# A change to a kernel

A Trainium2 kernel in raw Bass. Each change is traced through the code before it is run; then its result is given, and at the end why.

## The inputs

From the reference program:

~~~python
D_MODEL = 2048
BATCH = 1
SEQ = 256
DEPTH = 1
N_META = 16
D_MIX = D_MODEL
D_SC = D_MIX // 2
D_CF = D_MIX - D_SC
SC_WIDTH = 3
CF_WIDTH = 31
D_IN = 3 * D_SC + 2 * D_CF
D_FF = 5632
FFN_RES_SCALE = 0.5
EPS = 1e-6
kernel_name = "hymba_parallel_shortconv_conformer_macaron"
_drawn_inputs = setup_inputs
def setup_inputs(seed: int = 0) -> dict:
    key = jax.random.key(seed)
    ks = jax.random.split(key, 24)
    f32 = jnp.float32
    nrm = lambda k, shape, scale: (jax.random.normal(k, shape, f32) * scale).astype(f32)
    gain = lambda k, shape: 1.0 + 0.05 * jax.random.normal(k, shape, f32)
    L = DEPTH
    return {
        "x": jax.random.normal(ks[0], (BATCH, SEQ, D_MODEL), f32),
        "meta_tokens": nrm(ks[1], (N_META, D_MODEL), 1.0),
        "ffn1_norm": gain(ks[2], (L, D_MODEL)),
        "ffn1_w_gate": nrm(ks[3], (L, D_MODEL, D_FF), D_MODEL ** -0.5),
        "ffn1_w_up": nrm(ks[4], (L, D_MODEL, D_FF), D_MODEL ** -0.5),
        "ffn1_w_down": nrm(ks[5], (L, D_FF, D_MODEL), D_FF ** -0.5),
        "mix_norm": gain(ks[6], (L, D_MODEL)),
        "w_in": nrm(ks[7], (L, D_MODEL, D_IN), D_MODEL ** -0.5),
        "b_in": nrm(ks[8], (L, D_IN), 0.02),
        "conv_sc_w": nrm(ks[9], (L, SC_WIDTH, D_SC), SC_WIDTH ** -0.5),
        "conv_cf_w": nrm(ks[10], (L, CF_WIDTH, D_CF), CF_WIDTH ** -0.5),
        "conv_cf_b": nrm(ks[11], (L, D_CF), 0.02),
        "ln_cf_g": gain(ks[12], (L, D_CF)),
        "ln_cf_b": nrm(ks[13], (L, D_CF), 0.02),
        "w_out": nrm(ks[14], (L, D_MIX, D_MODEL), D_MIX ** -0.5),
        "ffn2_norm": gain(ks[15], (L, D_MODEL)),
        "ffn2_w_gate": nrm(ks[16], (L, D_MODEL, D_FF), D_MODEL ** -0.5),
        "ffn2_w_up": nrm(ks[17], (L, D_MODEL, D_FF), D_MODEL ** -0.5),
        "ffn2_w_down": nrm(ks[18], (L, D_FF, D_MODEL), D_FF ** -0.5),
        "final_norm": gain(ks[19], (D_MODEL,)),
    }
def setup_inputs(seed=0):
    import zlib
    import numpy as np
    out = dict(_drawn_inputs(seed))
    spreads = {}
    factors = {'b_in': 2.828, 'conv_cf_b': 4.561, 'ln_cf_g': 2.959, 'ln_cf_b': 8.0, 'ffn2_norm': 3.503}
    for name, (base, spread) in spreads.items():
        noise = np.random.default_rng([zlib.crc32(name.encode()), seed]).standard_normal(out[name].shape)
        drawn = base * np.exp(spread * noise) if base else spread * noise
        out[name] = __import__('jax').numpy.asarray(drawn.astype(out[name].dtype))
    for name, factor in factors.items():
        out[name] = (out[name] * factor).astype(out[name].dtype)
    return out
~~~

## The kernel

This version passes the check below. Parts that the changes do not touch are left out, as marked.

~~~python
from contextlib import ExitStack
import concourse.bass as bass
from concourse import mybir
ALU = mybir.AluOpType
ACT = mybir.ActivationFunctionType
F32 = mybir.dt.float32
F32R = mybir.dt.float32r
P = 128
EPS = 1e-6
BLOCK = 1024
RING = 4
BANK = 512
SET = 4
def build(nc, x, meta_tokens, ffn1_norm, ffn1_w_gate, ffn1_w_up, ffn1_w_down, mix_norm, w_in, b_in,
          conv_sc_w, conv_cf_w, conv_cf_b, ln_cf_g, ln_cf_b, w_out,
          ffn2_norm, ffn2_w_gate, ffn2_w_up, ffn2_w_down, final_norm, out):
    D = x.shape[2]
    SEQ = x.shape[1]
    META = meta_tokens.shape[0]
    T = META + SEQ
    FF = ffn1_w_gate.shape[2]
    KD = D // P
    KF = FF // P
    DS = conv_sc_w.shape[2]
    KS = DS // P
    SCW = conv_sc_w.shape[1]
    CFW = conv_cf_w.shape[1]
    PAD = CFW - 1 - META
    HALVES = SEQ // P
    ALL = slice(0, T)
    KEPT = slice(META, T)
    G_FF = KF // 2
    G_D = KD // SET
    G_MIX = KS // 2
    G_B = KS // SET
    N_GU = 2 * KD // 4
    N_DOWN = KF // 2
    N_B = KD // 2
    N_OUT = KS // 2
# ... lines 40 to 49 left out
    before = {b[0]: a[0] for a, b in zip(sizes, sizes[1:])}
    with ExitStack() as ctx:
        def sb(name, shape, dt=F32):
            return ctx.enter_context(nc.sbuf_tensor(name, shape, dt))
        def sem(name):
            return ctx.enter_context(nc.semaphore(name))
        ps = ctx.enter_context(nc.psum_tensor("ps", [P, 2 * SET, BANK], F32))
# ... lines 57 to 59 left out
        a_at = nc.sbuf_base - 4 * 2 * KF * T
        raw = [sb(f"raw{i}", [P, BLOCK]) for i in range(RING)]
        w_hi = [sb(f"w_hi{i}", [P, BLOCK], F32R) for i in range(RING)]
        w_lo = [sb(f"w_lo{i}", [P, BLOCK], F32R) for i in range(RING)]
        res = sb("res", [P, KD, T])
        t1 = sb("t1", [P, 2, T])
        t2 = sb("t2", [P, 2, T])
        rstd = sb("rstd", [P, T])
        sq_sum = sb("sq_sum", [P, T])
        sq = sb("sq", [P, 2, T])
        step = sb("step", [P, 3, T])
        par = sb("par", [P, 4, P])
        gain1 = sb("gain1", [P, KD])
        ident = sb("ident", [P, P])
        ones = sb("ones", [P, P])
        ident2 = sb("ident2", [P, P])
        tok = sb("tok", [P, 4, HALVES])
        tok_sums = sb("tok_sums", [P, HALVES, G_D])
        def at(name, offset, shape, dt=F32):
            return nc.alloc_sbuf_tensor_at(name, shape, dt, offset=offset)
        x_hi = at("x_hi", x_at, [P, KD, T], F32R)
        x_lo = at("x_lo", x_at + 4 * KD * T, [P, KD, T], F32R)
# ... lines 82 to 84 left out
        a_hi = at("a_hi", a_at, [P, KF, T], F32R)
        a_lo = at("a_lo", a_at + 4 * KF * T, [P, KF, T], F32R)
        x_tok = at("x_tok", a_at, [P, HALVES, D])
        m_tok = at("m_tok", a_at + 4 * HALVES * D, [P, D])
        par_rows = at("par_rows", a_at + 4 * (HALVES + 1) * D, [P, 4, P])
        gain_rows = at("gain_rows", a_at + 4 * (HALVES + 1) * D + 16 * P, [KD, P])
        tile_bytes = 4 * SEQ
# ... lines 92 to 102 left out
        PRODUCTS = 6
# ... lines 104 to 109 left out
        for name, _, n in rows0:
# ... lines 111 to 113 left out
        n_rows = [used + SCW * KS, b_in.shape[1] // P, P, CFW * KS - P]
        def param(name, i):
            if name == "ffn1":
                return gain1[:, i:i + 1]
            return par[:, 0, row0[name] + i:row0[name] + i + 1]
        def bias_in(i):
            return par[:, 1, i:i + 1]
        def cf_tap(k, c):
            row = k * KS + c
            return par[:, 2 + row // P, row % P:row % P + 1]
        raw_loaded = [sem(f"raw_loaded{i}") for i in range(RING)]
        hi_ready = sem("hi_ready")
        lo_ready = sem("lo_ready")
        block_used = sem("block_used")
        emptied = sem("emptied")
        gain_loaded, gain_turned, gain_ready = sem("gain_loaded"), sem("gain_turned"), sem("gain_ready")
        par_loaded, x_loaded = sem("par_loaded"), [sem(f"x_loaded{i}") for i in range(5)]
        ones_set, ident_zero, ident_set = sem("ones_set"), sem("ident_zero"), sem("ident_set")
        par_turned, par_ready, x_turned = sem("par_turned"), sem("par_ready"), sem("x_turned")
        gain_of = {"start": "ffn1", "down1": "mix", "out_cf": "ffn2"}
        xhi_ready, xlo_ready, sq_ready, sum_ready, stats_done, var_ready, sd_ready, newton = (
            {n: sem(f"{what}_{n}") for n in gain_of}
            for what in ("xhi_ready", "xlo_ready", "sq_ready", "sum_ready", "stats_done", "var_ready",
                         "sd_ready", "newton"))
        silu_ready, prod_ready, ahi_ready, alo_ready = (
            {n: sem(f"{what}_{n}") for n in ("gu1", "gu2")}
# ... lines 140 to 155 left out
        def before_block(phase, g, i):
            return block0[phase] + i + n_blocks[phase] * g
        def slot(phase, g, i):
            return (n_blocks[phase] * g + i) % RING if isinstance(g, int) else i % RING
        def turn(phase, g, i):
            if isinstance(g, int):
                return (block0[phase] + n_blocks[phase] * g + i) // RING
            return (block0[phase] + i) // RING + n_blocks[phase] // RING * g
        def banks_before(phase, g):
            return KD + SET * group0[phase] + SET * g
        def previous(phase, g):
            if not isinstance(g, int) or g > 0:
                return phase, g - 1
            return (before[phase], n_groups[before[phase]] - 1) if phase in before else ("", 0)
        def over_all_but_two(engine, phase, body):
            n = n_groups[phase]
            body(0, 0)
            body(1, 1)
            if n > SET:
                with engine.Fori(2, n, 2) as g:
                    body(g, 0)
                    body(g + 1, 1)
            else:
                for g in range(2, n):
                    body(g, g % 2)
        def over_groups(engine, phase, body):
            n = n_groups[phase]
            body(0, 0)
            if n > SET:
                with engine.Fori(1, n - 1, 2) as g:
                    body(g, 1)
                    body(g + 1, 0)
            else:
                for g in range(1, n - 1):
                    body(g, g % 2)
            if n > 1:
                body(n - 1, 1)
        NEAR = SEQ + -(-(SCW - 1) // 4) * 4
        width = {"gu1": T, "down1": T, "ag": T, "cv": NEAR, "b": SEQ, "out_sc": SEQ, "out_cf": SEQ,
                 "gu2": SEQ, "down2": SEQ}
        def tokens(phase):
            return slice(T - width[phase], T)
        STEPS = CFW - 1
# ... lines 199 to 207 left out
        def steps_after(phase, b):
            if phase not in spread or b >= len(spread[phase]):
                return []
            q = first_step[phase] + sum(spread[phase][:b])
            return [(*divmod(i, STEPS), i) for i in range(q, min(q + spread[phase][b], STEPS * KS // 2))]
        out_pieces = [slice(g * BANK, (g + 1) * BANK) for g in range(G_D)]
        start_squares = [buffer[:, j, :] for buffer in (sq, t1, t2) for j in range(2)]
        block = ctx.enter_context(nc.Block())
        @block.sync
        def _(sp):
            def load_x(i):
                cols = slice(i * (D // 4), (i + 1) * (D // 4))
                sp.dma_start(x_tok[:, :, cols],
                             x[0, :, cols].rearrange("(h p) d -> p h d", p=P)).then_inc(x_loaded[i], 16)
            def load(phase, g, i, src, n):
                ahead, s = before_block(phase, g, i), slot(phase, g, i)
                if not isinstance(ahead, int) or ahead >= RING:
                    sp.wait_ge(lo_ready, ahead - (RING - 1))
                sp.dma_start(raw[s][:, :].rearrange("p (c n) -> p c n", n=n), src).then_inc(raw_loaded[s], 16)
            def paired(phase, wa, wb, col_a, col_b):
                rows = [w.rearrange("(q c p) n -> q p c n", c=4, p=P) for w in (wa, wb)]
                def body(g, parity):
                    for i in range(n_blocks[phase]):
                        if phase == "gu1" and isinstance(g, int) and g == 0 and i < 4:
                            load_x(i)
                        src = rows[i % 2][i // 2, :, :, bass.ds(g * 256 + (col_a, col_b)[i % 2], 256)]
                        load(phase, g, i, src, 256)
                over_groups(sp, phase, body)
            def single(phase, w, first_row):
                rows = w.rearrange("(k c p) n -> k p c n", c=2, p=P)
                def body(g, parity):
                    for i in range(n_blocks[phase]):
                        load(phase, g, i, rows[first_row // (2 * P) + i, :, :, bass.ds(g * 512, 512)], 512)
                        if phase == "down2" and g == 0 and i == RING:
                            sp.wait_ge(block_used, block0["down2"])
                            sp.dma_start(gain_tok[:, :], final_norm.unsqueeze(0).broadcast_to([P, D])
                                         ).then_inc(gain_spread, 16)
                over_groups(sp, phase, body)
            paired("gu1", ffn1_w_gate[0], ffn1_w_up[0], 0, 0)
            single("down1", ffn1_w_down[0], 0)
            paired("ag", w_in[0], w_in[0], 3 * DS, 4 * DS)
            paired("cv", w_in[0], w_in[0], DS, 2 * DS)
            single("b", w_in[0], 0)
            single("out_sc", w_out[0], 0)
            single("out_cf", w_out[0], DS)
            paired("gu2", ffn2_w_gate[0], ffn2_w_up[0], 0, 0)
            single("down2", ffn2_w_down[0], 0)
            for i, cols in enumerate(out_pieces):
                sp.wait_ge(o_scaled_s, i + 1)
                sp.dma_start(out[0, 0:P, cols], o_tok[:, 0, cols]).then_inc(stored, 16)
                sp.wait_ge(o_scaled_v, i + 1)
                sp.dma_start(out[0, P:2 * P, cols], o_tok[:, 1, cols]).then_inc(stored, 16)
            sp.wait_ge(stored, 32 * len(out_pieces))
        @block.gpsimd
        def _(pool):
            pool.memset(ident[:, :], 0.0).then_inc(ident_zero, 1)
            pool.wait_ge(ident_zero, 1)
            pool.affine_select(out=ident[:, :], in_=ident[:, :], compare_op=ALU.not_equal, fill=1.0, base=0,
                               pattern=[[-1, P]], channel_multiplier=1).then_inc(ident_set, 1)
            pool.memset(ident2[:, :], 0.0).then_inc(ident_zero, 1)
            pool.wait_ge(ident_zero, 2)
            pool.affine_select(out=ident2[:, :], in_=ident2[:, :], compare_op=ALU.not_equal, fill=2.0, base=0,
                               pattern=[[-1, P]], channel_multiplier=1).then_inc(ident_set, 1)
            for name, src, n in rows0:
                pool.dma_start(par_rows[row0[name]:row0[name] + n, 0, :],
                               src.rearrange("(r p) -> r p", p=P)).then_inc(par_loaded, 16)
            pool.dma_start(par_rows[row0["sc_w"]:n_rows[0], 0, :],
                           conv_sc_w[0].rearrange("k (c p) -> (k c) p", p=P)).then_inc(par_loaded, 16)
            pool.dma_start(par_rows[0:n_rows[1], 1, :],
                           b_in[0].rearrange("(r p) -> r p", p=P)).then_inc(par_loaded, 16)
            taps = conv_cf_w[0].rearrange("k (c p) -> (k c) p", p=P)
            pool.dma_start(par_rows[0:P, 2, :], taps[0:P, :]).then_inc(par_loaded, 16)
            pool.dma_start(par_rows[0:n_rows[3], 3, :], taps[P:P + n_rows[3], :]).then_inc(par_loaded, 16)
            pool.wait_ge(sq_ready["start"], 1)
            pool.tensor_copy(sq_sum[:, :], start_squares[0]).then_inc(sum_ready["start"], 1)
            for t in range(1, KD):
                pool.wait_ge(sq_ready["start"], t + 1)
                pool.wait_ge(sum_ready["start"], t)
                pool.tensor_tensor(sq_sum[:, :], sq_sum[:, :], start_squares[t % len(start_squares)],
                                   ALU.add).then_inc(sum_ready["start"], 1)
        @block.tensor
        def _(pe):
            def turn_x(c, bank):
                cols = slice(c * P, (c + 1) * P)
                pe.transpose(ps[:, bank, 0:META], m_tok[0:META, cols], ident[0:META, 0:META])
                for h in range(HALVES):
                    m = pe.transpose(ps[:, bank, META + h * P:META + (h + 1) * P], x_tok[:, h, cols], ident[:, :])
                m.then_inc(x_turned, 1)
            def start_between(i):
                if i == 1:
                    pe.wait_ge(par_loaded, 16 * (len(rows0) + 4))
                    pe.wait_ge(emptied, 5)
                    for s in range(4):
                        pe.transpose(ps[:, 4, s * P:s * P + n_rows[s]], par_rows[0:n_rows[s], s, :],
                                     ident[0:n_rows[s], 0:n_rows[s]]).then_inc(par_turned, 1)
                    for c in (8, 9, 10, 11):
                        if c == 8:
                            pe.wait_ge(x_loaded[2], 16)
                        if c == 11:
                            pe.wait_ge(par_ready, 4)
                        else:
                            pe.wait_ge(emptied, c - 2)
                        turn_x(c, 4 + (c - 7) % 4)
                if i == 3:
                    pe.wait_ge(x_loaded[3], 16)
                    for c in (12, 13, 14, 15):
                        pe.wait_ge(emptied, c - 3)
                        turn_x(c, 4 + (c - 7) % 4)
            pe.wait_ge(ident_set, 1)
            pe.wait_ge(gain_loaded, 16)
            pe.transpose(ps[:, 7, 0:KD], gain_rows[:, :], ident[0:KD, 0:KD]).then_inc(gain_turned, 1)
            pe.wait_ge(x_loaded[4], 16)
            for c in range(8):
                if c % 4 == 0:
                    pe.wait_ge(x_loaded[c // 4], 16)
                if c == 7:
                    pe.wait_ge(gain_ready, 1)
                turn_x(c, c)
            def product(bank, n, w_high, w_low, act_high, act_low, first, last):
                dst = ps[:, bank, 0:n]
                pe.matmul(dst, w_high, act_high, start=first, stop=False)
                pe.matmul(dst, w_high, act_low, start=False, stop=False)
                return pe.matmul(dst, w_low, act_high, start=False, stop=last)
            def start_group(phase, g):
                if phase == "gu1" and isinstance(g, int) and g == 0:
                    pe.wait_ge(emptied, SET)
                else:
                    pe.wait_ge(emptied, banks_before(phase, g) - SET)
            def start_block(phase, g, i):
                pe.wait_ge(lo_ready, before_block(phase, g, i) + 1)
            def square_sums(norm, phase):
                pe.wait_ge(sum_ready[norm], KD)
                pe.matmul(ps[:, 7, 0:width[phase]], ones[:, :], sq_sum[:, tokens(phase)],
                          start=True, stop=True).then_inc(stats_done[norm], 1)
            def paired(phase, norm):
                toks = tokens(phase)
                def body(g, parity):
                    first_group = isinstance(g, int) and g == 0
                    start_group(phase, g)
                    if norm and isinstance(g, int) and g == 1:
                        pe.wait_ge(var_ready[norm], 1)
                    for i in range(n_blocks[phase]):
                        s = slot(phase, g, i)
                        start_block(phase, g, i)
                        for j in range(2):
                            for c in range(4):
                                k = 4 * (i // 2) + c
                                if norm and first_group and i % 2 == 0 and j == 0:
                                    pe.wait_ge(xlo_ready[norm], k + 1)
                                cols = slice(c * 256 + j * P, c * 256 + (j + 1) * P)
                                m = product(SET * parity + 2 * (i % 2) + j, width[phase],
                                            w_hi[s][:, cols], w_lo[s][:, cols],
                                            x_hi[:, k, toks], x_lo[:, k, toks], k == 0, k == KD - 1)
                        m.then_inc(block_used, 1)
                        if norm and first_group and i == (6 if norm == "start" else 3):
                            square_sums(norm, phase)
                        if norm == "start" and first_group:
                            start_between(i)
                over_groups(pe, phase, body)
            def single_group(phase, g, parity, high, low, first_k, toks, n_k, ready, per_block, extra=None):
                start_group(phase, g)
                for i in range(n_blocks[phase]):
                    s = slot(phase, g, i) if isinstance(g, int) else (n_blocks[phase] * parity + i) % RING
                    start_block(phase, g, i)
                    if ready is not None and isinstance(g, int) and g == 0:
                        pe.wait_ge(ready, per_block(i))
                    for j in range(SET):
                        for c in range(2):
                            k = 2 * i + c
                            cols = slice(c * 512 + j * P, c * 512 + (j + 1) * P)
                            m = product(SET * parity + j, width[phase], w_hi[s][:, cols], w_lo[s][:, cols],
                                        high[:, first_k + k, toks], low[:, first_k + k, toks],
                                        k == 0, k == n_k - 1)
                    m.then_inc(block_used, 1)
                    if extra:
                        extra(n_blocks[phase] * g + i)
# ... lines 384 to 408 left out
            def layernorm_sums(b):
                if b == 6:
                    pe.wait_ge(ln_added, KS)
                    pe.wait_ge(emptied, banks_before("out_sc", 1))
                    pe.matmul(ps[:, 0, SEQ:2 * SEQ], ones[:, :], ln_sum[:, :],
                              start=True, stop=True).then_inc(ln_mean_done, 1)
                if b == 10:
                    pe.wait_ge(ln_var_sum, 1)
                    pe.wait_ge(emptied, banks_before("out_sc", 2))
                    pe.matmul(ps[:, SET, SEQ:2 * SEQ], ones[:, :], ln_sum[:, :],
                              start=True, stop=True).then_inc(ln_var_done, 1)
                if b == 7:
                    pe.wait_ge(ln_mu_set, 1)
                if b == 11:
                    pe.wait_ge(ln_var, 1)
            pe.wait_ge(ones_set, 1)
            paired("gu1", "start")
            for g in range(G_D):
                single_group("down1", g, g % 2, a_hi, a_lo, 0, ALL, KF, alo_ready["gu1"], lambda i: i + 1)
# ... lines 428 to 437 left out
            paired("gu2", "out_cf")
            pe.wait_ge(ident_set, 2)
            for g in range(G_D):
                last_group(g)
        @block.scalar
        def _(act):
            act.dma_start(gain_rows[0:KD, :], ffn1_norm[0].rearrange("(r p) -> r p", p=P)).then_inc(gain_loaded, 16)
            act.dma_start(m_tok[0:META, :], meta_tokens).then_inc(x_loaded[4], 16)
            def high(phase, g, i):
                s = slot(phase, g, i)
                act.wait_ge(raw_loaded[s], 16 * turn(phase, g, i) + 16)
                ahead = before_block(phase, g, i)
                if not isinstance(ahead, int) or ahead >= RING:
                    act.wait_ge(block_used, ahead - (RING - 1))
                act.activation(w_hi[s][:, :], raw[s][:, :], ACT.Copy).then_inc(hi_ready, 1)
            def operand(phase, norm, t):
                toks = tokens(phase)
                act.wait_ge(emptied, t + 1 if norm == "start" else banks_before(norm, 0) + t + 1)
                dst = x_hi[:, t, toks]
                act.activation(dst, res[:, t, toks], ACT.Copy,
                               scale=param(gain_of[norm], t)).then_inc(xhi_ready[norm], 1)
            def square(phase, norm, t):
                toks = tokens(phase)
                if t >= 2:
                    act.wait_ge(sum_ready[norm], t - 1)
                act.activation(sq[:, t % 2, toks], res[:, t, toks], ACT.Square).then_inc(sq_ready[norm], 1)
            def token_squares(g, h):
                act.activation(sq_tok[:, h, :], ps[:, HALVES * g + h, :], ACT.Square, scale=0.5,
                               accum_out=tok_sums[:, h, g:g + 1]).then_inc(sums_set, 1)
            def root(norm, phase):
                act.wait_ge(var_ready[norm], 1)
                act.activation(step[:, 1, tokens(phase)], step[:, 0, tokens(phase)],
                               ACT.Sqrt).then_inc(sd_ready[norm], 1)
# ... lines 471 to 534 left out
            def layernorm(b):
# ... lines 536 to 542 left out
                if b in (15, 16):
                    half = slice(SET * (b - 15), SET * (b - 14))
                    act.wait_ge(normed, b - 14)
                    for c in range(half.start, half.stop):
                        act.activation(y_f[:, c, :], zc[:, c, :], ACT.Silu, scale=param("ln_g", c),
                                       bias=param("ln_b", c)).then_inc(ycf_ready, 1)
                    act.wait_ge(ycf_ready, half.stop)
                    act.activation(y_hi[:, KS + half.start:KS + half.stop, :], y_f[:, half, :],
                                   ACT.Copy).then_inc(ycf_hi, 1)
            act.wait_ge(gain_turned, 1)
            act.activation(gain1[:, :], ps[:, 7, 0:KD], ACT.Copy).then_inc(gain_ready, 1)
            act.wait_ge(gain_ready, 1)
            for q in range(4):
                high("gu1", 0, 2 * q)
                for t in range(4 * q, 4 * q + 4):
                    operand("gu1", "start", t)
                high("gu1", 0, 2 * q + 1)
                for t in range(4 * q, 4 * q + 4):
                    if t >= len(start_squares):
                        act.wait_ge(sum_ready["start"], t - len(start_squares) + 1)
                    act.activation(start_squares[t % len(start_squares)], res[:, t, :],
                                   ACT.Square).then_inc(sq_ready["start"], 1)
                if q == 1:
                    act.wait_ge(par_turned, 4)
                    for s in range(4):
                        act.activation(par[:, s, 0:n_rows[s]], ps[:, 4, s * P:s * P + n_rows[s]],
                                       ACT.Copy).then_inc(par_ready, 1)
            act.wait_ge(par_ready, 4)
            def phase_blocks(phase, norm=None, between=None):
                def body(g, parity):
                    for i in range(n_blocks[phase]):
                        if not (phase == "gu1" and isinstance(g, int) and g == 0):
                            high(phase, g, i)
                        if i in (3, 4, 5):
                            finish(phase, *previous(phase, g), i - 3)
                        if norm and isinstance(g, int) and g == 1 and i == 1:
                            root(norm, phase)
                        if phase in spread:
                            conv_products(phase, n_blocks[phase] * g + i)
                        if between:
                            between(n_blocks[phase] * g + i)
                over_all_but_two(act, phase, body)
# ... lines 585 to 606 left out
        def _(dve):
            dve.memset(ones[:, :], 1.0).then_inc(ones_set, 1)
            def low(phase, g, i):
                s = slot(phase, g, i)
                dve.wait_ge(hi_ready, before_block(phase, g, i) + 1)
                dve.tensor_tensor(w_lo[s][:, :], raw[s][:, :], w_hi[s][:, :].bitcast(F32),
                                  ALU.subtract).then_inc(lo_ready, 1)
            def operand(phase, norm, t):
                toks = tokens(phase)
                dve.wait_ge(xhi_ready[norm], t + 1)
                dve.scalar_tensor_tensor(x_lo[:, t, toks], res[:, t, toks], param(gain_of[norm], t),
                                         x_hi[:, t, toks].bitcast(F32), ALU.mult,
                                         ALU.subtract).then_inc(xlo_ready[norm], 1)
            def add_square(phase, norm, t):
                toks = tokens(phase)
                dve.wait_ge(sq_ready[norm], t + 1)
                if t == 0:
                    dve.tensor_copy(sq_sum[:, toks], sq[:, 0, toks]).then_inc(sum_ready[norm], 1)
                else:
                    dve.wait_ge(sum_ready[norm], t)
                    dve.tensor_tensor(sq_sum[:, toks], sq_sum[:, toks], sq[:, t % 2, toks],
                                      ALU.add).then_inc(sum_ready[norm], 1)
            def inverse_root(dst, var, sd, y, q, sd_done, steps):
                dve.wait_ge(sd_done, 1)
                dve.reciprocal(y, sd).then_inc(steps, 1)
                dve.wait_ge(steps, 1)
                dve.tensor_tensor(q, var, y, ALU.mult).then_inc(steps, 1)
                dve.wait_ge(steps, 2)
                dve.tensor_tensor(q, q, y, ALU.mult).then_inc(steps, 1)
                dve.wait_ge(steps, 3)
                dve.tensor_scalar(q, q, -0.5, 1.5, ALU.mult, ALU.add).then_inc(steps, 1)
                dve.wait_ge(steps, 4)
                dve.tensor_tensor(dst, q, y, ALU.mult).then_inc(steps, 1)
                dve.wait_ge(steps, 5)
            def over_two(row, w, n=2):
                return row.unsqueeze(1).broadcast_to([P, n, w])
# ... lines 643 to 725 left out
            def token_gain(g, h):
                if g == 0 and h == 0:
                    dve.wait_ge(gain_spread, 16)
                dve.wait_ge(sums_set, HALVES * g + h + 1)
                cols = slice(BANK * g, BANK * (g + 1))
                dve.scalar_tensor_tensor(o_tok[:, h, cols], ps[:, HALVES * g + h, :], 0.5, gain_tok[:, cols],
                                         ALU.mult, ALU.mult).then_inc(tok_read, 1)
# ... lines 733 to 758 left out
            def layernorm(b):
# ... lines 760 to 777 left out
                if b in (13, 14):
                    half = slice(SET * (b - 13), SET * (b - 12))
                    dve.tensor_tensor(zc[:, half, :], zc[:, half, :], over_two(ln_rstd[:, :], SEQ, SET),
                                      ALU.mult).then_inc(normed, 1)
                if b in (15, 16):
                    half = slice(SET * (b - 15), SET * (b - 14))
                    dve.wait_ge(ycf_hi, b - 14)
                    dve.tensor_tensor(y_lo[:, KS + half.start:KS + half.stop, :], y_f[:, half, :],
                                      y_hi[:, KS + half.start:KS + half.stop, :].bitcast(F32),
                                      ALU.subtract).then_inc(ycf_lo, 1)
            for q in range(4):
                for t in range(4 * q, 4 * q + 4):
                    dve.wait_ge(x_turned, t + 1)
                    bank = t if t < 8 else 4 + (t - 7) % 4
                    dve.tensor_copy(res[:, t, :], ps[:, bank, 0:T]).then_inc(emptied, 1)
                low("gu1", 0, 2 * q)
                for t in range(4 * q, 4 * q + 4):
                    operand("gu1", "start", t)
                low("gu1", 0, 2 * q + 1)
            parity_of = [0]
            def phase_blocks(phase, norm=None, between=None):
                def body(g, parity):
                    parity_of[0] = 1 - parity
                    for i in range(n_blocks[phase]):
                        if not (phase == "gu1" and isinstance(g, int) and g == 0):
                            low(phase, g, i)
                        if i in (2, 3, 4):
                            finish(*previous(phase, g), i - 2)
                        if norm and isinstance(g, int) and g == 0 and i == 7:
                            toks = tokens(phase)
                            dve.wait_ge(stats_done[norm], 1)
                            dve.tensor_scalar(step[:, 0, toks], ps[:, 7, 0:width[phase]], 1.0 / D, EPS,
                                              ALU.mult, ALU.add).then_inc(var_ready[norm], 1)
                        if norm and isinstance(g, int) and g == 1 and i == 1:
                            toks = tokens(phase)
                            inverse_root(rstd[:, toks], step[:, 0, toks], step[:, 1, toks], sq[:, 0, toks],
                                         step[:, 2, toks], sd_ready[norm], newton[norm])
                        if between:
                            between(n_blocks[phase] * g + i)
                return body
            def run(phase, norm=None, between=None):
                over_all_but_two(dve, phase, phase_blocks(phase, norm, between))
            run("gu1", "start")
            run("down1")
            def ag_between(b):
                if b == 4:
                    dve.memset(z[:, :, 0:PAD], 0.0).then_inc(pad_set, 1)
                conv_adds("ag", b)
            def out_between(b):
                conv_adds("out_sc", b)
                layernorm(b)
# ... lines 829 to 849 left out
_INS = ["x", "meta_tokens", "ffn1_norm", "ffn1_w_gate", "ffn1_w_up", "ffn1_w_down", "mix_norm", "w_in",
        "b_in", "conv_sc_w", "conv_cf_w", "conv_cf_b", "ln_cf_g", "ln_cf_b", "w_out",
        "ffn2_norm", "ffn2_w_gate", "ffn2_w_up", "ffn2_w_down", "final_norm"]
def kernel(**inputs):
# ... lines 854 to 858 left out
    for name in _INS:
        a = np.ascontiguousarray(inputs[name])
        arrays[f"in_{name}"] = a
        args.append(nc.dram_tensor(f"in_{name}", a.shape, mybir.dt.from_np(a.dtype), kind="ExternalInput").ap())
    out = nc.dram_tensor("out_y", inputs["x"].shape, F32, kind="ExternalOutput").ap()
# ... lines 864 to 866 left out
~~~

## The check

Each version is built for the chip and then run in the instruction-level simulator with its race detector on. The run must end, and the outputs must be finite and agree with the reference within bounds. A version can fail by a data race, a semaphore race, a deadlock, NaN or inf, wrong values, a read of memory that it has not written, or a refusal by the build. The simulator fills memory that was never written with NaN and refuses most reads of bytes that still belong to an earlier tile. The race detector takes semaphore waits and drains, with what follows from them, as order. Queue order serves between TensorE's matmuls and transposes, except in the row-tile case below; on another engine it does not order a compute instruction's write after an earlier compute instruction's read, whatever the distance. It also counts as data races, when nothing orders them, two engines on one PSUM bank and 32-partition quadrant, reads included; two matmuls from different row tiles of one tiling mode into one bank and quadrant; and two Pool instructions in which different Q7 cores both read or both write the same 16 partitions, the cores being counted from each operand's start partition. A wait on an engine's compute instruction covers its earlier compute instructions. Most reads of SBUF or PSUM bytes last written under another tensor's name are refused, padding included.

## Change 1, to the kernel above

~~~diff
--- before.py
+++ after.py
@@ -62,8 +62,8 @@
         w_hi = [sb(f"w_hi{i}", [P, BLOCK], F32R) for i in range(RING)]
         w_lo = [sb(f"w_lo{i}", [P, BLOCK], F32R) for i in range(RING)]
         res = sb("res", [P, KD, T])
-        t1 = sb("t1", [P, 2, T])
-        t2 = sb("t2", [P, 2, T])
+        t12 = sb("t12", [P, 4, T])
+        t1, t2 = t12[:, 0:2, :], t12[:, 2:4, :]
         rstd = sb("rstd", [P, T])
         sq_sum = sb("sq_sum", [P, T])
         sq = sb("sq", [P, 2, T])
@@ -75,6 +75,7 @@
         ident2 = sb("ident2", [P, P])
         tok = sb("tok", [P, 4, HALVES])
         tok_sums = sb("tok_sums", [P, HALVES, G_D])
+        x_sums, meta_sum = tok[:, 0:3, :].rearrange("p s h -> p h s"), tok[:, 3, 0:1]
         def at(name, offset, shape, dt=F32):
             return nc.alloc_sbuf_tensor_at(name, shape, dt, offset=offset)
         x_hi = at("x_hi", x_at, [P, KD, T], F32R)
@@ -85,7 +86,7 @@
         a_hi = at("a_hi", a_at, [P, KF, T], F32R)
         a_lo = at("a_lo", a_at + 4 * KF * T, [P, KF, T], F32R)
         x_tok = at("x_tok", a_at, [P, HALVES, D])
-        m_tok = at("m_tok", a_at + 4 * HALVES * D, [P, D])
+        m_rows = at("m_rows", a_at + 4 * HALVES * D, [P, HALVES, P])
         par_rows = at("par_rows", a_at + 4 * (HALVES + 1) * D, [P, 4, P])
         gain_rows = at("gain_rows", a_at + 4 * (HALVES + 1) * D + 16 * P, [KD, P])
         tile_bytes = 4 * SEQ
@@ -127,7 +128,9 @@
         block_used = sem("block_used")
         emptied = sem("emptied")
         gain_loaded, gain_turned, gain_ready = sem("gain_loaded"), sem("gain_turned"), sem("gain_ready")
-        par_loaded, x_loaded = sem("par_loaded"), [sem(f"x_loaded{i}") for i in range(5)]
+        par_loaded, x_loaded = sem("par_loaded"), [sem(f"x_loaded{i}") for i in range(4)]
+        meta_loaded, meta_turned, meta_ready = sem("meta_loaded"), sem("meta_turned"), sem("meta_ready")
+        first_hi, first_lo, x_squared = sem("first_hi"), sem("first_lo"), sem("x_squared")
         ones_set, ident_zero, ident_set = sem("ones_set"), sem("ident_zero"), sem("ident_set")
         par_turned, par_ready, x_turned = sem("par_turned"), sem("par_ready"), sem("x_turned")
         gain_of = {"start": "ffn1", "down1": "mix", "out_cf": "ffn2"}
@@ -211,7 +214,8 @@
             q = first_step[phase] + sum(spread[phase][:b])
             return [(*divmod(i, STEPS), i) for i in range(q, min(q + spread[phase][b], STEPS * KS // 2))]
         out_pieces = [slice(g * BANK, (g + 1) * BANK) for g in range(G_D)]
-        start_squares = [buffer[:, j, :] for buffer in (sq, t1, t2) for j in range(2)]
+        WARM_UP = 8
+        HALF_BLOCK = slice(0, BLOCK // 2), slice(BLOCK // 2, BLOCK)
         block = ctx.enter_context(nc.Block())
         @block.sync
         def _(sp):
@@ -228,8 +232,9 @@
                 rows = [w.rearrange("(q c p) n -> q p c n", c=4, p=P) for w in (wa, wb)]
                 def body(g, parity):
                     for i in range(n_blocks[phase]):
-                        if phase == "gu1" and isinstance(g, int) and g == 0 and i < 4:
-                            load_x(i)
+                        if phase == "gu1" and isinstance(g, int) and g == 0:
+                            for q in {0: (0,), 2: (1,), 4: (2, 3)}.get(i, ()):
+                                load_x(q)
                         src = rows[i % 2][i // 2, :, :, bass.ds(g * 256 + (col_a, col_b)[i % 2], 256)]
                         load(phase, g, i, src, 256)
                 over_groups(sp, phase, body)
@@ -268,6 +273,7 @@
             pool.wait_ge(ident_zero, 2)
             pool.affine_select(out=ident2[:, :], in_=ident2[:, :], compare_op=ALU.not_equal, fill=2.0, base=0,
                                pattern=[[-1, P]], channel_multiplier=1).then_inc(ident_set, 1)
+            pool.wait_ge(x_loaded[1], 16)
             for name, src, n in rows0:
                 pool.dma_start(par_rows[row0[name]:row0[name] + n, 0, :],
                                src.rearrange("(r p) -> r p", p=P)).then_inc(par_loaded, 16)
@@ -278,65 +284,53 @@
             taps = conv_cf_w[0].rearrange("k (c p) -> (k c) p", p=P)
             pool.dma_start(par_rows[0:P, 2, :], taps[0:P, :]).then_inc(par_loaded, 16)
             pool.dma_start(par_rows[0:n_rows[3], 3, :], taps[P:P + n_rows[3], :]).then_inc(par_loaded, 16)
-            pool.wait_ge(sq_ready["start"], 1)
-            pool.tensor_copy(sq_sum[:, :], start_squares[0]).then_inc(sum_ready["start"], 1)
-            for t in range(1, KD):
-                pool.wait_ge(sq_ready["start"], t + 1)
-                pool.wait_ge(sum_ready["start"], t)
-                pool.tensor_tensor(sq_sum[:, :], sq_sum[:, :], start_squares[t % len(start_squares)],
-                                   ALU.add).then_inc(sum_ready["start"], 1)
         @block.tensor
         def _(pe):
-            def turn_x(c, bank):
-                cols = slice(c * P, (c + 1) * P)
-                pe.transpose(ps[:, bank, 0:META], m_tok[0:META, cols], ident[0:META, 0:META])
-                for h in range(HALVES):
-                    m = pe.transpose(ps[:, bank, META + h * P:META + (h + 1) * P], x_tok[:, h, cols], ident[:, :])
-                m.then_inc(x_turned, 1)
+            def turn_pair(q):
+                if q % 2 == 0:
+                    pe.wait_ge(x_loaded[q // 2], 16)
+                if q >= 3:
+                    pe.wait_ge(emptied, 2 * (q - 2))
+                for c in (2 * q, 2 * q + 1):
+                    for h in range(HALVES):
+                        at_col = c % 2 * SEQ + h * P
+                        m = pe.transpose(ps[:, 4 + q % 3, at_col:at_col + P], x_tok[:, h, c * P:(c + 1) * P],
+                                         ident[:, :])
+                m.then_inc(x_turned, 2)
             def start_between(i):
-                if i == 1:
+                if i in (0, 1, 3):
+                    for q in {0: (2, 3), 1: (4, 5), 3: (6, 7)}[i]:
+                        turn_pair(q)
+                if i == 5:
                     pe.wait_ge(par_loaded, 16 * (len(rows0) + 4))
-                    pe.wait_ge(emptied, 5)
+                    pe.wait_ge(emptied, KD)
                     for s in range(4):
                         pe.transpose(ps[:, 4, s * P:s * P + n_rows[s]], par_rows[0:n_rows[s], s, :],
                                      ident[0:n_rows[s], 0:n_rows[s]]).then_inc(par_turned, 1)
-                    for c in (8, 9, 10, 11):
-                        if c == 8:
-                            pe.wait_ge(x_loaded[2], 16)
-                        if c == 11:
-                            pe.wait_ge(par_ready, 4)
-                        else:
-                            pe.wait_ge(emptied, c - 2)
-                        turn_x(c, 4 + (c - 7) % 4)
-                if i == 3:
-                    pe.wait_ge(x_loaded[3], 16)
-                    for c in (12, 13, 14, 15):
-                        pe.wait_ge(emptied, c - 3)
-                        turn_x(c, 4 + (c - 7) % 4)
+            pe.wait_ge(ones_set, 1)
+            for _ in range(WARM_UP):
+                pe.matmul(ps[:, 0, 0:P], ones[:, :], ones[:, :], start=True, stop=True)
             pe.wait_ge(ident_set, 1)
             pe.wait_ge(gain_loaded, 16)
-            pe.transpose(ps[:, 7, 0:KD], gain_rows[:, :], ident[0:KD, 0:KD]).then_inc(gain_turned, 1)
-            pe.wait_ge(x_loaded[4], 16)
-            for c in range(8):
-                if c % 4 == 0:
-                    pe.wait_ge(x_loaded[c // 4], 16)
-                if c == 7:
-                    pe.wait_ge(gain_ready, 1)
-                turn_x(c, c)
+            pe.transpose(ps[:, 3, 0:KD], gain_rows[:, :], ident[0:KD, 0:KD]).then_inc(gain_turned, 1)
+            pe.wait_ge(meta_loaded, 16 * HALVES)
+            for h in range(HALVES):
+                m = pe.transpose(ps[:, 7, h * P:(h + 1) * P], m_rows[:, h, :], ident[:, :])
+            m.then_inc(meta_turned, 1)
+            for q in (0, 1):
+                turn_pair(q)
             def product(bank, n, w_high, w_low, act_high, act_low, first, last):
                 dst = ps[:, bank, 0:n]
                 pe.matmul(dst, w_high, act_high, start=first, stop=False)
                 pe.matmul(dst, w_high, act_low, start=False, stop=False)
                 return pe.matmul(dst, w_low, act_high, start=False, stop=last)
             def start_group(phase, g):
-                if phase == "gu1" and isinstance(g, int) and g == 0:
-                    pe.wait_ge(emptied, SET)
-                else:
+                if phase != "gu1" or not isinstance(g, int) or g > 0:
                     pe.wait_ge(emptied, banks_before(phase, g) - SET)
             def start_block(phase, g, i):
                 pe.wait_ge(lo_ready, before_block(phase, g, i) + 1)
             def square_sums(norm, phase):
-                pe.wait_ge(sum_ready[norm], KD)
+                pe.wait_ge(sum_ready[norm], 5 if norm == "start" else KD)
                 pe.matmul(ps[:, 7, 0:width[phase]], ones[:, :], sq_sum[:, tokens(phase)],
                           start=True, stop=True).then_inc(stats_done[norm], 1)
             def paired(phase, norm):
@@ -346,14 +340,22 @@
                     start_group(phase, g)
                     if norm and isinstance(g, int) and g == 1:
                         pe.wait_ge(var_ready[norm], 1)
+                        if norm == "start":
+                            pe.wait_ge(par_ready, 4)
                     for i in range(n_blocks[phase]):
                         s = slot(phase, g, i)
-                        start_block(phase, g, i)
-                        for j in range(2):
-                            for c in range(4):
+                        opening = norm == "start" and first_group
+                        if opening and i == 0:
+                            pe.wait_ge(first_lo, 1)
+                        else:
+                            start_block(phase, g, i)
+                        for j, c in ([(j, c) for c in range(4) for j in range(2)] if opening
+                                     else [(j, c) for j in range(2) for c in range(4)]):
                                 k = 4 * (i // 2) + c
                                 if norm and first_group and i % 2 == 0 and j == 0:
                                     pe.wait_ge(xlo_ready[norm], k + 1)
+                                if opening and i == 0 and c == 2 and j == 0:
+                                    start_block(phase, g, i)
                                 cols = slice(c * 256 + j * P, c * 256 + (j + 1) * P)
                                 m = product(SET * parity + 2 * (i % 2) + j, width[phase],
                                             w_hi[s][:, cols], w_lo[s][:, cols],
@@ -421,7 +423,6 @@
                     pe.wait_ge(ln_mu_set, 1)
                 if b == 11:
                     pe.wait_ge(ln_var, 1)
-            pe.wait_ge(ones_set, 1)
             paired("gu1", "start")
             for g in range(G_D):
                 single_group("down1", g, g % 2, a_hi, a_lo, 0, ALL, KF, alo_ready["gu1"], lambda i: i + 1)
@@ -442,7 +443,10 @@
         @block.scalar
         def _(act):
             act.dma_start(gain_rows[0:KD, :], ffn1_norm[0].rearrange("(r p) -> r p", p=P)).then_inc(gain_loaded, 16)
-            act.dma_start(m_tok[0:META, :], meta_tokens).then_inc(x_loaded[4], 16)
+            for h in range(HALVES):
+                meta_half = meta_tokens[:, h * (D // 2):(h + 1) * (D // 2)]
+                act.dma_start(m_rows[:, h, :],
+                              meta_half.rearrange("t (c p) -> c t p", p=P)).then_inc(meta_loaded, 16)
             def high(phase, g, i):
                 s = slot(phase, g, i)
                 act.wait_ge(raw_loaded[s], 16 * turn(phase, g, i) + 16)
@@ -452,7 +456,7 @@
                 act.activation(w_hi[s][:, :], raw[s][:, :], ACT.Copy).then_inc(hi_ready, 1)
             def operand(phase, norm, t):
                 toks = tokens(phase)
-                act.wait_ge(emptied, t + 1 if norm == "start" else banks_before(norm, 0) + t + 1)
+                act.wait_ge(emptied, 2 * (t // 2) + 2 if norm == "start" else banks_before(norm, 0) + t + 1)
                 dst = x_hi[:, t, toks]
                 act.activation(dst, res[:, t, toks], ACT.Copy,
                                scale=param(gain_of[norm], t)).then_inc(xhi_ready[norm], 1)
@@ -549,24 +553,48 @@
                     act.wait_ge(ycf_ready, half.stop)
                     act.activation(y_hi[:, KS + half.start:KS + half.stop, :], y_f[:, half, :],
                                    ACT.Copy).then_inc(ycf_hi, 1)
+            def square_x(h, half):
+                act.wait_ge(x_loaded[2 * half + 1], 16)
+                act.activation(t12[:, :, :].rearrange("p a t -> p (a t)")[:, 0:D // 2],
+                               x_tok[:, h, half * (D // 2):(half + 1) * (D // 2)], ACT.Square,
+                               accum_out=x_sums[:, h, half:half + 1]).then_inc(x_squared, 1)
             act.wait_ge(gain_turned, 1)
-            act.activation(gain1[:, :], ps[:, 7, 0:KD], ACT.Copy).then_inc(gain_ready, 1)
+            act.activation(gain1[:, :], ps[:, 3, 0:KD], ACT.Copy).then_inc(gain_ready, 1)
             act.wait_ge(gain_ready, 1)
-            for q in range(4):
+            act.wait_ge(raw_loaded[0], 16)
+            act.activation(w_hi[0][:, HALF_BLOCK[0]], raw[0][:, HALF_BLOCK[0]], ACT.Copy).then_inc(first_hi, 1)
+            act.wait_ge(meta_ready, 1)
+            for t in (0, 1):
+                operand("gu1", "start", t)
+            act.activation(w_hi[0][:, HALF_BLOCK[1]], raw[0][:, HALF_BLOCK[1]], ACT.Copy).then_inc(hi_ready, 1)
+            for t in (2, 3):
+                operand("gu1", "start", t)
+            high("gu1", 0, 1)
+            for q in range(1, 4):
                 high("gu1", 0, 2 * q)
                 for t in range(4 * q, 4 * q + 4):
                     operand("gu1", "start", t)
-                high("gu1", 0, 2 * q + 1)
-                for t in range(4 * q, 4 * q + 4):
-                    if t >= len(start_squares):
-                        act.wait_ge(sum_ready["start"], t - len(start_squares) + 1)
-                    act.activation(start_squares[t % len(start_squares)], res[:, t, :],
-                                   ACT.Square).then_inc(sq_ready["start"], 1)
+                if q == 3:
+                    high("gu1", 0, 7)
                 if q == 1:
-                    act.wait_ge(par_turned, 4)
-                    for s in range(4):
-                        act.activation(par[:, s, 0:n_rows[s]], ps[:, 4, s * P:s * P + n_rows[s]],
-                                       ACT.Copy).then_inc(par_ready, 1)
+                    act.wait_ge(meta_loaded, 16 * HALVES)
+                    act.activation(t12[:, 0, 0:HALVES * P], m_rows[:, :, :].rearrange("p h n -> p (h n)"),
+                                   ACT.Square, accum_out=meta_sum).then_inc(x_squared, 1)
+                    act.wait_ge(x_squared, 1)
+                    square_x(0, 0)
+                if q == 2:
+                    act.wait_ge(x_squared, 2)
+                    square_x(1, 0)
+                if q == 3:
+                    for h in range(HALVES):
+                        act.wait_ge(x_squared, 3 + h)
+                        square_x(h, 1)
+                else:
+                    high("gu1", 0, 2 * q + 1)
+            act.wait_ge(par_turned, 4)
+            for s in range(4):
+                act.activation(par[:, s, 0:n_rows[s]], ps[:, 4, s * P:s * P + n_rows[s]],
+                               ACT.Copy).then_inc(par_ready, 1)
             act.wait_ge(par_ready, 4)
             def phase_blocks(phase, norm=None, between=None):
                 def body(g, parity):
@@ -785,15 +813,45 @@
                     dve.tensor_tensor(y_lo[:, KS + half.start:KS + half.stop, :], y_f[:, half, :],
                                       y_hi[:, KS + half.start:KS + half.stop, :].bitcast(F32),
                                       ALU.subtract).then_inc(ycf_lo, 1)
-            for q in range(4):
-                for t in range(4 * q, 4 * q + 4):
-                    dve.wait_ge(x_turned, t + 1)
-                    bank = t if t < 8 else 4 + (t - 7) % 4
-                    dve.tensor_copy(res[:, t, :], ps[:, bank, 0:T]).then_inc(emptied, 1)
+            def copy_pair(q):
+                dve.wait_ge(x_turned, 2 * q + 2)
+                dve.tensor_copy(res[:, 2 * q:2 * q + 2, META:T],
+                                ps[:, 4 + q % 3, :].rearrange("p (c t) -> p c t", c=2)).then_inc(emptied, 2)
+            dve.wait_ge(meta_turned, 1)
+            dve.tensor_copy(res[:, :, 0:META],
+                            ps[:, 7, 0:HALVES * P].rearrange("p (c t) -> p c t", t=META)).then_inc(meta_ready, 1)
+            copy_pair(0)
+            copy_pair(1)
+            dve.wait_ge(first_hi, 1)
+            dve.tensor_tensor(w_lo[0][:, HALF_BLOCK[0]], raw[0][:, HALF_BLOCK[0]],
+                              w_hi[0][:, HALF_BLOCK[0]].bitcast(F32), ALU.subtract).then_inc(first_lo, 1)
+            for t in (0, 1):
+                operand("gu1", "start", t)
+            dve.wait_ge(hi_ready, 1)
+            dve.tensor_tensor(w_lo[0][:, HALF_BLOCK[1]], raw[0][:, HALF_BLOCK[1]],
+                              w_hi[0][:, HALF_BLOCK[1]].bitcast(F32), ALU.subtract).then_inc(lo_ready, 1)
+            for t in (2, 3):
+                operand("gu1", "start", t)
+            low("gu1", 0, 1)
+            for q in range(1, 4):
+                copy_pair(2 * q)
+                copy_pair(2 * q + 1)
                 low("gu1", 0, 2 * q)
                 for t in range(4 * q, 4 * q + 4):
                     operand("gu1", "start", t)
                 low("gu1", 0, 2 * q + 1)
+            dve.wait_ge(ident_set, 1)
+            dve.tensor_reduce(sq_sum[:, 0:META], ident[:, :].rearrange("p (c t) -> p t c", t=META),
+                              mybir.AxisListType.X, ALU.add).then_inc(sum_ready["start"], 1)
+            dve.wait_ge(x_squared, 1 + 2 * HALVES)
+            dve.tensor_tensor(x_sums[:, :, 2], x_sums[:, :, 0], x_sums[:, :, 1],
+                              ALU.add).then_inc(sum_ready["start"], 1)
+            dve.wait_ge(sum_ready["start"], 2)
+            dve.tensor_scalar(sq_sum[:, 0:META], sq_sum[:, 0:META], meta_sum, None,
+                              ALU.mult).then_inc(sum_ready["start"], 1)
+            for h in range(HALVES):
+                dve.tensor_scalar(sq_sum[:, META + h * P:META + (h + 1) * P], ident[:, :], x_sums[:, h, 2:3], None,
+                                  ALU.mult).then_inc(sum_ready["start"], 1)
             parity_of = [0]
             def phase_blocks(phase, norm=None, between=None):
                 def body(g, parity):
~~~

### Trace

1. The diff, in order.
- `t12` replaces `t1`/`t2`, which become views; same bytes.
- `x_sums`, `meta_sum` are views of `tok`; `m_rows` [128,2,128] replaces `m_tok`.
- Semaphores `meta_*`, `first_hi`, `first_lo`, `x_squared`; `x_loaded` shrinks to 4.
- SP: `load_x` at i = 0, 2, 4. Pool waits `x_loaded[1]`; its square sums go.
- PE: warm-up in bank 0, gain in bank 3, meta in bank 7, pairs in banks 4 to 6, par in bank 4 after block 5; new waits; block 0 in halves.
- ACT: meta DMAs, half-block casts, squares with `accum_out`, par copies moved last.
- DVE: `copy_pair`, meta copy, half-block lows, diagonal `sq_sum`.

2. Views and space. D=2048, T=272, KD=16. `t12` holds 4·272 = 1088 floats; the flattened slice 0:1024 fits. `m_rows` occupies 1024 bytes at `a_at`+16384 and ends before `par_rows` at `a_at`+24576. `par_rows` and `gain_rows` end at +27136, inside `a_hi` (44·272·4 = 47872). There is no SBUF growth.

3. Meta layout. Per half, `"t (c p) -> c t p"` gives [8,16,128]; the destination `m_rows[:, h, :]` is [128,128], so partition c·16+t holds chunk 8h+c of token t if elements pair in order. Both have 16384 elements, and c and t (strides 128 and 2048) cannot merge into one source dimension. Would the builder demand equal ranks? No printed line settles this; the other printed DMAs match in shape. It remains a small build risk. The destination's partition step stays in dim 0, as the Trainium skill's "DMA: Bandwidth & Descriptors" requires. The transposes put column h·128+c·16+t in bank 7, and `"p (c t) -> p c t", t=META` yields [128,16,16] for `res[:, :, 0:META]`. The order is right.

4. Pairs. `turn_pair(q)` writes four 128-column blocks, 512 floats, exactly one bank, and adds 2 to `x_turned`. `copy_pair(q)` waits 2q+2 and views the bank as [128,2,256] into `res[:, 2q:2q+2, 16:272]`. Is a bank rewritten too soon? q=3 reuses bank 4 after `emptied` ≥ 2 (pair 0); q=4 bank 5 after 4; q=7 bank 5 after 10 (pair 4). Every reuse waits for the copy three pairs back. Loads: even q waits `x_loaded[q // 2]`, each piece being 512 columns, two pairs. Closed.

5. Banks 0 to 3 in group 0. The `emptied` ≥ SET wait has gone. Warm-up writes bank 0 on the same PE queue; its result is never read, and block 0 begins with start=True. Gain occupies bank 3, read by ACT into `gain1`. Could block 1, which writes banks 2 and 3, meet that read? PE's block 0 waits `first_lo`; DVE's producer waits `first_hi`; ACT waited `gain_ready` before that cast. The chain orders the read first.

6. Banks 4 and 7. Par transposes in bank 4 follow `pe.wait_ge(emptied, KD)`, so pair 6 has been copied. ACT reads after `par_turned` ≥ 4. Group 1 uses banks 4 to 7 and first waits `emptied` ≥ 16+4−4 = 16, and its first block `lo_ready` ≥ 9, which follows DVE's read of bank 7 and, through `hi_ready` ≥ 9, ACT's par copies. Bank 7's meta copy precedes DVE's five sums, for which `square_sums` waits. No unordered bank access remains here.

7. Block 0 in halves. Columns 0:512 are c = 0 and 1, 512:1024 are c = 2 and 3. PE waits `first_lo` for the first half and, at c == 2, j == 0, `lo_ready` ≥ 1. ACT increments `hi_ready` and DVE `lo_ready` only with the second half, so the block counts stay 1, 2, … . SP's reload of `raw[0]` waits `lo_ready` ≥ 1, which follows both ACT and both DVE reads. Swapping j and c interleaves banks 0 and 1 (2 and 3 in odd blocks); each bank still gets start only at k == 0, so the zero region of the Trainium skill's "PSUM — Partial Sum Buffer", one bank, is not shared between groups.

8. `xlo_ready` is waited at j == 0 for each k, before j == 1 uses it. In odd blocks k repeats values already waited for. Operand on ACT waits `emptied` 2(t//2)+2: t=0 gives 2, t=15 gives 16. Meta columns are covered by `meta_ready`, waited before t=0. DVE's low operand follows `xhi_ready`, which carries these orders and `gain1`.

9. Can the start cycle? SP issues x0, raw0, raw1, x1, raw2, raw3, x2, x3 with no wait. PE turns pairs 0 and 1; ACT and DVE finish block 0; PE runs it, then pairs 2 and 3. ACT's operands 4 to 7 need only those. ACT `high` 4 needs `block_used` ≥ 1. Pairs 4 and 5 follow block 1, whose `lo_ready` 2 needs ACT's `high` 1, issued before q=1. Pairs 6 and 7 follow block 3, needing `high` 3, issued at the end of q=1. ACT's operands 12 to 15 come after `high` 6, which needs `block_used` ≥ 3, also met. `high` 7 needs 4. PE block 6 needs lows already issued, and its sums need `x_squared` 5, which ACT reaches after `high` 7. Par copies come after those; PE has issued par transposes after block 5, needing only DMAs and `emptied` 16. Everything advances.

10. Squares. ACT outputs overlap in `t12`. Meta makes `x_squared` 1; `square_x(0,0)` waits 1, `(1,0)` waits 2, `(0,1)` waits 3, `(1,1)` waits 4; the total is 5, equal to DVE's 1+2·HALVES. Does waiting only `x_loaded[1]` or `[3]` miss an earlier piece? `x_loaded[0]` and `[2]` reach ACT through PE's transposes and `emptied` ≥ 8 and ≥ 16, already waited. Each `square_x` accumulator lands in `tok[:, half, h]`, written whole before DVE reads it.

11. Mathematics. `ident` times `x_sums[:, h, 2:3]` is diagonal; the ones matmul over partitions gives token h·128+p its full sum. For meta, reducing `"p (c t) -> p t c"` gives 1 where p%16 == t; multiplied by `meta_sum` and summed over partitions it adds the eight c, each already over both halves. Columns 0:16, 16:144 and 144:272 cover T. DVE's `sum_ready` reaches 1, 2; the wait for 2 protects the in-place read and the pointer scalars, the hazard in the Trainium skill's "VectorE: DVE Perf Modes". Then 3, 4, 5, matching PE's 5. `ident` is waited through `ident_set`.

12. Later reuse. The squares read `x_tok` on ACT, whose bytes become `a_hi`. ACT's `par_ready` ≥ 4 wait covers its earlier squares before group 1's finish; DVE's `x_squared` wait covers any use of `t2`. `finish` is left out, so its exact writers are not shown, but both engines are ordered. PE reads of the staging area end before `par_turned` 4 and `emptied` 16.

13. Operand legality. `then_inc(x_turned, 2)` and `then_inc(emptied, 2)` raise by two; thresholds are all even or behind both copies, so no count is short. The Trainium skill's overview speaks of compute semaphores by 1, and no line shows the builder enforcing that. Positional `tensor_reduce` and `tensor_scalar(..., None, ALU.mult)` have natural order, but their builder signatures are not printed.

14. Weighing. No ordering, value or space fault was found. The riskiest new access is the overlapping `t12` and `tok` traffic, closed by the `x_squared` chain and `dve.wait_ge(x_squared, 1 + 2 * HALVES)`. The residue is a build refusal over the meta DMA's shape or the increment of two, and neither is shown by a line. The forecast is a pass.

Verdict before the run: it passes the check (chance of passing: 82 in 100).

### Result

The version passed the check. It also gave the right result on a Trainium2 chip.

## Why change 1 passed

A near version failed with a data race:

~~~text
PsumBankConflict: PSUM bank conflict (core 0): PE WRITE(ps) and the earlier Activation READ(ps) both use PSUM bank 7, partitions 0-31, and nothing orders them: the earlier instruction is Activation instruction #4 and engine PE is only synchronized with Activation instructions through #0.
Prior Instruction I-9071 : ACT Activation wait:S[gain_turned]>=1 out=[dt.float32@gain1_set:[[16, 128], [1, 16]]] in=[dt.float32@ps_set+3840:[[4096, 128], [1, 16]], 0, 1, 0] func=ActivationFunctionType.Copy  update:S[gain_ready]++1
[cut]
~~~

From that version to this one:

~~~diff
--- before.py
+++ after.py
@@ -313,5 +313,5 @@
             pe.wait_ge(ident_set, 1)
             pe.wait_ge(gain_loaded, 16)
-            pe.transpose(ps[:, 7, 2 * P:2 * P + KD], gain_rows[:, :], ident[0:KD, 0:KD]).then_inc(gain_turned, 1)
+            pe.transpose(ps[:, 3, 0:KD], gain_rows[:, :], ident[0:KD, 0:KD]).then_inc(gain_turned, 1)
             pe.wait_ge(meta_loaded, 16 * HALVES)
             for h in range(HALVES):
@@ -560,5 +560,5 @@
                                accum_out=x_sums[:, h, half:half + 1]).then_inc(x_squared, 1)
             act.wait_ge(gain_turned, 1)
-            act.activation(gain1[:, :], ps[:, 7, 2 * P:2 * P + KD], ACT.Copy).then_inc(gain_ready, 1)
+            act.activation(gain1[:, :], ps[:, 3, 0:KD], ACT.Copy).then_inc(gain_ready, 1)
             act.wait_ge(gain_ready, 1)
             act.wait_ge(raw_loaded[0], 16)
~~~

The easiest place to break was PSUM at the start, where the change drops the `emptied` wait before group 0 and moves the gain columns. `pe.transpose(ps[:, 3, 0:KD], ...)` writes columns 0 to 15 of bank 3, and ACT reads them into `gain1`. The next PE write to that bank is block 1 of group 0. Before it, PE meets `pe.wait_ge(first_lo, 1)`; DVE raises `first_lo` after `dve.wait_ge(first_hi, 1)`; ACT raises `first_hi` only after `act.wait_ge(gain_ready, 1)`. So the read is ordered before the write.

The near version put the gain in bank 7, at columns 2·128 = 256 to 271. The next PE instructions, after only `pe.wait_ge(meta_loaded, 16 * HALVES)`, are the meta transposes into bank 7, columns 0 to 255. The message names an ACT read at `ps_set+3840`, which is 7·512+256, and a PE write in bank 7; the message does not print that write, but the meta transposes are the only PE writes to bank 7 after the gain transpose that no wait orders after this read, since every later one follows `pe.wait_ge(first_lo, 1)`. Disjoint columns do not help: the message and the Trainium skill's PSUM page both count by bank and 32-partition quadrant. Here the gain has its own bank until the chain above has run.

The trace in hindsight. The forecast was right. Step 5 decided it: it names bank 3 and gives the `first_lo`, `first_hi`, `gain_ready` chain. Step 6 covers the later uses of bank 7. Recounted: pair reuse waits of 2 to 10, `x_squared` total 5, `sum_ready` total 5, 1088 floats in `t12`. Step 3's doubt over the meta DMA's shape, and step 13's over the increment of two and the positional operands, were guesses about the builder; the pass settles them. Step 12 rested on left-out lines of `finish`; the pass agrees with it.

To carry over. When a start-up sequence moves a small PE result to another PSUM bank, find the next PE write anywhere in that bank and quadrant and trace a semaphore chain from the other engine's read to it; disjoint columns give no protection.
